# A change to a kernel

A Trainium2 kernel in Tile. Each change is traced through the code before it is run; then its result is given, and at the end why.

## The inputs

From the reference program:

~~~python
D_MODEL = 2048
BATCH = 1
SEQ = 256
DEPTH = 1
NUM_MIXERS = 2
N_GLA_LAYERS = (DEPTH + NUM_MIXERS - 1) // NUM_MIXERS
N_GDN_LAYERS = DEPTH // NUM_MIXERS
EPS = 1e-6
CHUNK = 64
PLE_DIM = 256
D_FF = ((8 * D_MODEL + 3 * 256 - 1) // (3 * 256)) * 256
GLA_HEADS = 4
GLA_DK = D_MODEL // (2 * GLA_HEADS)
GLA_DV = D_MODEL // GLA_HEADS
GLA_KEY_DIM = GLA_HEADS * GLA_DK
GLA_VAL_DIM = GLA_HEADS * GLA_DV
GLA_GATE_RANK = 16
GLA_GATE_NORM = 16.0
GLA_PROJ = 2 * GLA_KEY_DIM + 2 * GLA_VAL_DIM + 2 * GLA_GATE_RANK
GDN_QK_HEADS = D_MODEL // 128
GDN_V_HEADS = 2 * GDN_QK_HEADS
GDN_DK = 128
GDN_DV = 128
GDN_KEY_DIM = GDN_QK_HEADS * GDN_DK
GDN_VAL_DIM = GDN_V_HEADS * GDN_DV
GDN_CONV_DIM = 2 * GDN_KEY_DIM + GDN_VAL_DIM
CONV_W = 5
GDN_PROJ = GDN_CONV_DIM + GDN_VAL_DIM + 4 * GDN_V_HEADS
HEAD_DIM = 64
A_HEADS = 8
A_WIDTH = A_HEADS * HEAD_DIM
CHUNK_2 = 128
B_WIDTH = 768
CONV_WIDTH = 3
DILATION_PATTERNS = ((128, 1), (512, 4), (2048, 16))
D_FF_2 = 4 * D_MODEL
def setup_inputs(seed=0):
    out = dict(first_inputs(seed))
    for name, value in second_inputs(seed + 1).items():
        if name != "x":
            out[name + "_2"] = value
    return out
def setup_inputs(seed=0):
    import zlib
    import numpy as np
    out = dict(_drawn_inputs(seed))
    spreads = {}
    factors = {'ple_norm': 5.79,
     'attn_norm_2': 2.733,
     'q_norm_2': 44.828,
     'k_norm_2': 42.734,
     'mlp_norm_2': 11.393,
     'sgu_b_2': 4.743}
    for name, (base, spread) in spreads.items():
        noise = np.random.default_rng([zlib.crc32(name.encode()), seed]).standard_normal(out[name].shape)
        drawn = base * np.exp(spread * noise) if base else spread * noise
        out[name] = __import__('jax').numpy.asarray(drawn.astype(out[name].dtype))
    for name, factor in factors.items():
        out[name] = (out[name] * factor).astype(out[name].dtype)
    return out
~~~

## The kernel

This version passes the check below.

~~~python
from collections import deque
from contextlib import ExitStack
import concourse.bass as bass
import concourse.tile as tile
from concourse import mybir
from concourse._compat import with_exitstack
from concourse.masks import make_identity
F32 = mybir.dt.float32
F32R = mybir.dt.float32r
BF16 = mybir.dt.bfloat16
I32 = mybir.dt.int32
U8 = mybir.dt.uint8
AF = mybir.ActivationFunctionType
ALU = mybir.AluOpType
AX = mybir.AxisListType
PSUM = bass.MemoryType.PSUM
P = 128
T = 256
D = 2048
DFF = 5632
DFF2 = 8192
EPS = 1e-6
NEG = -1.0e30
LOOKAHEAD = 4
RAW_BUFS = 6
WAIT = 1
class Act:
    def __init__(self, nkt):
        self.nkt = nkt
        self.tiles = {}
        self.ready = [False] * nkt
@with_exitstack
def block_kernel(
    ctx: ExitStack,
    tc: tile.TileContext,
    x, p, mixer_norm, gla_w_in, gla_w_gate_up, gla_b_gate, gla_out_norm, gla_w_out,
    ffn_norm, ffn_w_in, ffn_w_out, ple_norm, ple_w_gate, ple_w_proj, final_norm,
    attn_norm_2, w_in_2, sgu_w_2, sgu_b_2, conv_w_2, q_norm_2, k_norm_2, w_out_2,
    mlp_norm_2, w_mlp_in_2, w_mlp_out_2, out,
):
    nc = tc.nc
    x, p, out = x[0], p[0, 0], out[0]
    gla_w_in, gla_w_out = gla_w_in[0], gla_w_out[0]
    ffn_w_in, ffn_w_out = ffn_w_in[0], ffn_w_out[0]
    ple_w_gate, ple_w_proj = ple_w_gate[0], ple_w_proj[0]
    w_in_2, w_out_2 = w_in_2[0], w_out_2[0]
    w_mlp_in_2, w_mlp_out_2 = w_mlp_in_2[0], w_mlp_out_2[0]
    const = ctx.enter_context(tc.tile_pool(name="const", bufs=1))
    small = ctx.enter_context(tc.tile_pool(name="small", bufs=20))
    slots = ctx.enter_context(tc.tile_pool(name="slots", bufs=33))
    rawp = ctx.enter_context(tc.tile_pool(name="rawp", bufs=RAW_BUFS))
    whp = ctx.enter_context(tc.tile_pool(name="whp", bufs=LOOKAHEAD + 1))
    wlp = ctx.enter_context(tc.tile_pool(name="wlp", bufs=LOOKAHEAD + 1))
    accp = ctx.enter_context(tc.tile_pool(name="accp", bufs=4, space=PSUM))
    auxp = ctx.enter_context(tc.tile_pool(name="auxp", bufs=4, space=PSUM))
    act = nc.scalar.activation
    vtt = nc.vector.tensor_tensor
    vts = nc.vector.tensor_scalar
    stt = nc.vector.scalar_tensor_tensor
    def slot(name, shape=(P, 1024), dtype=F32):
        return slots.tile(list(shape), dtype, tag="s", name=name)
    def aux(name="aux"):
        return auxp.tile([P, 512], F32, tag="aux", name=name)
    def sm(n, name="smt"):
        return small.tile([P, 64], F32, tag="sm", name=name)[:, 0:n]
    def a_tile(a, kt, part):
        key = (kt // 4, part)
        if key not in a.tiles:
            a.tiles[key] = slot(f"xt{'hl'[part]}", dtype=F32R)
        return a.tiles[key]
    def a_ap(a, kt, n, part):
        o = (kt % 4) * T
        return a_tile(a, kt, part)[:, o:o + n * T]
    def a_lhs(a, kt, tt, part):
        o = (kt % 4) * T + tt * P
        return a.tiles[kt // 4, part][:, o:o + P]
    def split_to(a, kt, n, src, gain=None):
        hi, lo = a_ap(a, kt, n, 0), a_ap(a, kt, n, 1)
        if gain is None:
            act(hi, src, AF.Copy)
            vtt(lo, src, hi.bitcast(F32), op=ALU.subtract)
        else:
            act(hi, src, AF.Copy, scale=gain)
            stt(lo, src, gain, hi.bitcast(F32), op0=ALU.mult, op1=ALU.subtract)
        for k in range(kt, kt + n):
            a.ready[k] = True
    def transpose_pair(a, kt, n, src, gains=None):
        pt = aux("trp")
        for i in range(n):
            for tt in range(2):
                o = i * T + tt * P
                nc.tensor.transpose(pt[:, o:o + P], src(kt + i, tt), ident)
        if gains is None:
            split_to(a, kt, n, pt[:, 0:n * T])
        else:
            for i in range(n):
                split_to(a, kt + i, 1, pt[:, i * T:(i + 1) * T], gains[kt + i])
    chunks = []
    state = {"load": 0, "split": 0, "tick": 0}
    deferred = deque()
    bg = deque()
    def defer(delay, fn):
        deferred.append((state["tick"] + delay, fn))
    def step_bg():
        for g in list(bg):
            try:
                if next(g) != WAIT:
                    return True
            except StopIteration:
                bg.remove(g)
                return True
        return False
    def run_deferred(force=False):
        done = False
        while deferred and (force or deferred[0][0] <= state["tick"]):
            _, fn = deferred.popleft()
            fn()
            done = True
            if force:
                break
        return done
    def need(cond):
        while not cond():
            if not run_deferred(True) and not step_bg():
                raise AssertionError("nothing left that would make the data")
    def tick():
        state["tick"] += 1
        run_deferred()
        step_bg()
    units = []
    def unit(segs, kts, a, evac, pre=None):
        n = sum(s[2] for s in segs)
        u = {"n": n, "a": a, "evac": evac, "chunks": [], "pre": pre}
        for i in range(0, len(kts), 2):
            c = {"segs": segs, "n": n, "kts": kts[i:i + 2]}
            u["chunks"].append(len(chunks))
            chunks.append(c)
        units.append(u)
    def emit_load(i):
        c = chunks[i]
        n = c["n"]
        raw = rawp.tile([P, 2, 512], F32, tag="raw", name="raw")
        o = 0
        r0 = c["kts"][0][1]
        for w, c0, wd in c["segs"]:
            nc.sync.dma_start(
                out=raw[:, :, o:o + wd],
                in_=w[r0:r0 + 2 * P, c0:c0 + wd].rearrange("(a q) n -> q a n", q=P),
            )
            o += wd
        c["raw"] = raw
    def emit_split(i):
        c = chunks[i]
        n = c["n"]
        raw = c.pop("raw")
        hi = whp.tile([P, 2, 512], F32R, tag="wh", name="wh")
        lo = wlp.tile([P, 2, 512], F32R, tag="wl", name="wl")
        act(hi[:, :, 0:n], raw[:, :, 0:n], AF.Copy)
        vtt(lo[:, :, 0:n], raw[:, :, 0:n], hi[:, :, 0:n].bitcast(F32), op=ALU.subtract)
        c["hi"], c["lo"] = hi, lo
    def advance(i):
        while state["split"] < min(i + 1, len(chunks)):
            while state["load"] < min(state["split"] + RAW_BUFS, len(chunks)):
                if state["load"] in before_load:
                    load_x_block(before_load[state["load"]])
                emit_load(state["load"])
                state["load"] += 1
            emit_split(state["split"])
            state["split"] += 1
    def run_unit(u):
        n, a = u["n"], u["a"]
        if u["pre"] is not None:
            u["pre"]()
        acc = [accp.tile([P, 512], F32, tag="acc", name="acc") for _ in range(2)]
        nch = len(u["chunks"])
        for ci, i in enumerate(u["chunks"]):
            c = chunks[i]
            for kt, _ in c["kts"]:
                need(lambda: a.ready[kt])
            advance(i + min(LOOKAHEAD, 1 + i))
            hi, lo = c.pop("hi"), c.pop("lo")
            for j, (kt, _) in enumerate(c["kts"]):
                first = ci == 0 and j == 0
                last = ci == nch - 1 and j == len(c["kts"]) - 1
                for tt in range(2):
                    o = acc[tt][:, 0:n]
                    nc.tensor.matmul(o, lhsT=a_lhs(a, kt, tt, 0), rhs=hi[:, j, 0:n],
                                     start=first, stop=False)
                    nc.tensor.matmul(o, lhsT=a_lhs(a, kt, tt, 0), rhs=lo[:, j, 0:n],
                                     start=False, stop=False)
                    nc.tensor.matmul(o, lhsT=a_lhs(a, kt, tt, 1), rhs=hi[:, j, 0:n],
                                     start=False, stop=last)
            if ci < nch - 1:
                tick()
        u["evac"]([t[:, 0:n] for t in acc])
        tick()
    def rsqrt_mean(ss, n, inv):
        m, s, y, t, r = (sm(n, nm) for nm in ("rm", "rs", "ry", "rt", "rr"))
        vts(m, ss, inv, EPS, op0=ALU.mult, op1=ALU.add)
        act(s, m, AF.Sqrt)
        nc.vector.reciprocal(y, s)
        vtt(t, y, y, op=ALU.mult)
        vtt(t, t, m, op=ALU.mult)
        vts(t, t, -0.5, 1.5, op0=ALU.mult, op1=ALU.add)
        vtt(r, y, t, op=ALU.mult)
        return r
    def sumsq(src, ss_col):
        act(junk[:, 0:src.shape[-1]], src, AF.Square, accum_out=ss_col)
    def token_scale(ss, nb):
        s = sm(2, "ssum")
        nc.vector.tensor_reduce(
            s, ss.rearrange("q (t b) -> q t b", b=nb), axis=AX.X, op=ALU.add)
        return rsqrt_mean(s, 2, 1.0 / D)
    hs = {}
    def h_ap(tt, c, w=512):
        return hs[tt, c // 2][:, (c % 2) * 512:(c % 2) * 512 + w]
    def h_src(kt, tt):
        return hs[tt, kt // 8][:, (kt % 8) * P:(kt % 8 + 1) * P]
    def defer_block(a, c, src, gains, late=0):
        defer(2 + late, lambda: transpose_pair(a, 4 * c, 2, src, gains))
        defer(3 + late, lambda: transpose_pair(a, 4 * c + 2, 2, src, gains))
    ctx.enter_context(tc.manual_schedule())
    ident = const.tile([P, P], F32, name="ident")
    junk = const.tile([P, 512], F32, name="junk")
    vec = const.tile([P, P], F32, name="vec")
    mixg = const.tile([P, 16], F32, name="mixg")
    make_identity(nc, ident)
    mrow = slot("mrow")
    nc.scalar.dma_start(out=mrow[0:16, 0:P], in_=mixer_norm[0].rearrange("(a q) -> a q", q=P))
    xs = {}
    for tt in range(2):
        for hf in range(2):
            xs[tt, hf] = slot("xs")
    def load_x_block(c):
        for tt in range(2):
            nc.sync.dma_start(
                out=xs[tt, c // 2][:, (c % 2) * 512:(c % 2 + 1) * 512],
                in_=x[tt * P:(tt + 1) * P, c * 512:(c + 1) * 512])
    load_x_block(0)
    before_load = {1: 1, 2: 2, 4: 3}
    wg = [slot("wg"), slot("wg")]
    vrow = slot("vrow")
    r = 0
    for z in range(2):
        nc.gpsimd.memset(wg[z][0:32, :], 0.0)
        nc.gpsimd.dma_start(out=wg[z][z * 16:(z + 1) * 16, :], in_=gla_w_gate_up[0, z])
    for v in (ffn_norm, ple_norm, attn_norm_2, mlp_norm_2):
        nc.gpsimd.dma_start(out=vrow[r:r + 16, 0:P], in_=v[0].rearrange("(a q) -> a q", q=P))
        r += 16
    nc.gpsimd.dma_start(out=vrow[64:80, 0:P], in_=gla_b_gate[0].rearrange("z (a q) -> (z a) q", q=P))
    nc.gpsimd.dma_start(out=vrow[80:84, 0:P], in_=gla_out_norm[0].rearrange("(a q) -> a q", q=P))
    nc.gpsimd.dma_start(out=vrow[84:92, 0:P], in_=sgu_b_2[0])
    for i in range(2):
        nc.gpsimd.dma_start(out=vrow[92:93, i * 64:(i + 1) * 64], in_=q_norm_2)
        nc.gpsimd.dma_start(out=vrow[93:94, i * 64:(i + 1) * 64], in_=k_norm_2)
    nc.gpsimd.dma_start(out=vrow[94:112, 0:P], in_=conv_w_2[0].rearrange("i (a q) -> (i a) q", q=P))
    G_FFN = [vec[:, k:k + 1] for k in range(0, 16)]
    G_PLE = [vec[:, k:k + 1] for k in range(16, 32)]
    G_ATT = [vec[:, k:k + 1] for k in range(32, 48)]
    G_MLP = [vec[:, k:k + 1] for k in range(48, 64)]
    B_GATE = [vec[:, k:k + 1] for k in range(64, 80)]
    G_OUT = [vec[:, 80 + k % 4:81 + k % 4] for k in range(16)]
    SGU_B = vec[:, 84:92]
    GQ, GK = vec[:, 92:93], vec[:, 93:94]
    CONV = [[vec[:, 94 + i * 6 + k:95 + i * 6 + k] for k in range(6)] for i in range(3)]
    gqk = const.tile([P, 1], F32, name="gqk")
    def transpose_consts():
        pt = aux("vt")
        nc.tensor.transpose(pt[:, 0:112], vrow[0:112, 0:P], ident[0:112, 0:112])
        nc.vector.tensor_copy(vec[:, 0:112], pt[:, 0:112])
        vts(gqk, GQ, GK, 0.125, op0=ALU.mult, op1=ALU.mult)
    x_a = Act(16)
    o_a = Act(16)
    f_a = Act(16)
    G_MIX = [mixg[:, k:k + 1] for k in range(16)]
    pt = aux("mt")
    nc.tensor.transpose(pt[:, 0:16], mrow[0:16, 0:P], ident[0:16, 0:16])
    nc.vector.tensor_copy(mixg, pt[:, 0:16])
    def x_src(kt, tt):
        return xs[tt, kt // 8][:, (kt % 8) * P:(kt % 8 + 1) * P]
    ss_x = sm(8, "ssx")
    def x_steps():
        for c in range(4):
            transpose_pair(x_a, 4 * c, 2, x_src, G_MIX)
            yield
            transpose_pair(x_a, 4 * c + 2, 2, x_src, G_MIX)
            yield
        for c in range(4):
            for tt in range(2):
                sumsq(xs[tt, c // 2][:, (c % 2) * 512:(c % 2 + 1) * 512],
                      ss_x[:, tt * 4 + c:tt * 4 + c + 1])
            if c % 2:
                yield
        st["r_x"] = token_scale(ss_x, 4)
        xs.clear()
        transpose_consts()
        yield
    st = {}
    qT = [slot("qT") for _ in range(2)]
    kT = [slot("kT") for _ in range(2)]
    TF, TP = {}, {}
    have = set()
    def evac_qk(parts):
        def f(acc):
            need(lambda: "r_x" in st)
            r_x = st["r_x"]
            stg = slot("stg")
            n = sum(w for _, _, w in parts)
            for tt in range(2):
                act(stg[:, tt * 512:tt * 512 + n], acc[tt], AF.Copy, scale=r_x[:, tt:tt + 1])
            def tr(kind, f0, o):
                def g():
                    if kind == "lr":
                        ptl = aux("lrt")
                        for tt in range(2):
                            nc.tensor.transpose(ptl[:, tt * P:(tt + 1) * P],
                                                stg[:, tt * 512:tt * 512 + P], ident)
                        lrT = const.tile([32, T], F32, name="lrT")
                        nc.scalar.copy(lrT, ptl[0:32, 0:T])
                        st["lrT"] = lrT
                    else:
                        ptq = aux("qkt")
                        for i in range(2):
                            for tt in range(2):
                                b = tt * 512 + o + i * P
                                nc.tensor.transpose(ptq[:, i * T + tt * P:i * T + (tt + 1) * P],
                                                    stg[:, b:b + P], ident)
                        dst = (qT if kind == "q" else kT)[f0 // 512]
                        d0 = (f0 % 512) // P * T
                        if kind == "q":
                            act(dst[:, d0:d0 + 512], ptq, AF.Copy, scale=0.0625)
                        else:
                            nc.vector.tensor_copy(dst[:, d0:d0 + 512], ptq)
                    have.add((kind, f0))
                return g
            o = 0
            for j, (kind, f0, w) in enumerate(parts):
                defer(1 + j, tr(kind, f0, o))
                o += w
        return f
    vs = {}
    def evac_v(c):
        def f(acc):
            for tt in range(2):
                if (tt, c // 2) not in vs:
                    vs[tt, c // 2] = slot("v")
                act(vs[tt, c // 2][:, (c % 2) * 512:(c % 2 + 1) * 512], acc[tt], AF.Copy,
                    scale=st["r_x"][:, tt:tt + 1])
            have.add(("v", c))
        return f
    sil = {}
    def evac_og(c):
        def f(acc):
            s = slot("sil")
            for tt in range(2):
                act(s[:, tt * 512:(tt + 1) * 512], acc[tt], AF.Silu, scale=st["r_x"][:, tt:tt + 1])
            sil[c] = s
        return f
    def gla_gate(hp):
        while "lrT" not in st:
            yield WAIT
        ab = []
        for z in range(2):
            g = slot("TF")
            TF[z, hp] = g
            a = slot("ab")
            ab.append(a)
            for hf in range(2):
                pg = aux("gk")
                for i in range(2):
                    dl = hp * 4 + hf * 2 + i
                    nc.tensor.matmul(pg[:, i * T:(i + 1) * T], lhsT=wg[z][0:32, dl * P:(dl + 1) * P],
                                     rhs=st["lrT"], start=True, stop=True)
                for i in range(2):
                    o = (hf * 2 + i) * T
                    b = B_GATE[z * 8 + hp * 4 + hf * 2 + i]
                    act(a[:, o:o + T], pg[:, i * T:(i + 1) * T], AF.Abs, bias=b)
                    vts(g[:, o:o + T], pg[:, i * T:(i + 1) * T], b, 0.0, op0=ALU.add, op1=ALU.min)
                yield
        for a in ab:
            act(a, a, AF.Exp, scale=-1.0)
        yield
        for a in ab:
            act(a, a, AF.Ln, bias=1.0)
        yield
        for z in range(2):
            vtt(TF[z, hp], TF[z, hp], ab[z], op=ALU.subtract)
        for z in range(2):
            act(TF[z, hp], TF[z, hp], AF.Exp, scale=0.0625)
        yield
    TP_OFF = {2: 0, 4: 512, 8: 768, 16: 896, 32: 960, 64: 992}
    def totals(z, hp, h):
        if h == 1:
            t = TF[z, hp]
        else:
            t = TP[z, hp][:, TP_OFF[h]:TP_OFF[h] + 1024 // h]
        return t.rearrange("q (a b) -> q a b", b=2)
    A_t = {}
    def gla_scores(hp, h, qf, qb, kf, kb):
        ptp = aux("gp")
        for hd in range(2):
            for jt in range(2):
                o = ptp[:, (hd * 2 + jt) * P:(hd * 2 + jt + 1) * P]
                it = 1 - jt if h == 128 else jt
                if h == 0:
                    runs = [(qf, kf, None)]
                elif h == 128:
                    runs = [(qf, kf, None) if jt == 0 else (qb, kb, None)]
                else:
                    runs = [(qf, kf, 1), (qb, kb, 0)]
                for qq, kk, s in runs:
                    for d in range(2):
                        b = (hd * 2 + d) * T
                        rhs, dst = qq[:, b + it * P:b + (it + 1) * P], o
                        if s is not None:
                            rhs = rhs.rearrange("q (a b h) -> q a b h", b=2, h=h)[:, :, s, :]
                            dst = o.rearrange("q (a b h) -> q a b h", b=2, h=h)[:, :, s, :]
                        nc.tensor.matmul(dst, lhsT=kk[:, b + jt * P:b + (jt + 1) * P], rhs=rhs,
                                         start=(d == 0), stop=(d == 1))
        return ptp
    def gla_levels(hp):
        while not all((kd, f0) in have for kd in "qk" for f0 in (hp * 512, hp * 512 + 256)):
            yield WAIT
        while (1, hp) not in TF:
            yield WAIT
        A = slot("A")
        A_t[hp] = A
        q, k = qT[hp], kT[hp]
        p0 = gla_scores(hp, 0, q, None, k, None)
        qf = slot("qf")
        vtt(qf, q, TF[0, hp], op=ALU.mult)
        for z in range(2):
            TP[z, hp] = slot("TP")
        yield
        act(A[:, 0:512], p0, AF.Copy, scale=2.0)
        kf = slot("kf")
        nc.scalar.copy(kf, k)
        qb, kb = q, k
        vtt(qb, q, TF[1, hp], op=ALU.mult)
        yield
        for h in (1, 2, 4, 8, 16, 32, 64, 128):
            pp = gla_scores(hp, h, qf, qb, kf, kb)
            if h < 64:
                for z in range(2):
                    t = totals(z, hp, h)
                    n = 1024 // (2 * h)
                    vtt(TP[z, hp][:, TP_OFF[2 * h]:TP_OFF[2 * h] + n], t[:, :, 0], t[:, :, 1],
                        op=ALU.mult)
            yield
            if h == 128:
                act(A[:, 512:1024], pp, AF.Copy)
                break
            sh = [P, 1024 // (2 * h), h]
            def half(tl, s):
                return tl.rearrange("q (a b h) -> q a b h", b=2, h=h)[:, :, s, :]
            def decay(tl, s, z):
                v = half(tl, s)
                vtt(v, v, totals(z, hp, h)[:, :, 1 - s:2 - s].to_broadcast(sh), op=ALU.mult)
            decay(qf, 1, 0)
            decay(qb, 0, 1)
            yield
            decay(kf, 0, 0)
            decay(kb, 1, 1)
            lv = h.bit_length() - 1
            nc.vector.copy_predicated(A[:, 0:512], gmask[:, lv * 512:(lv + 1) * 512], pp)
            yield
        for z in range(2):
            del TF[z, hp], TP[z, hp]
        st["lv", hp] = True
        yield
    os_ = {}
    r_os = {}
    def gla_av(hp):
        while ("lv", hp) not in st:
            yield WAIT
        A = A_t.pop(hp)
        os_[hp] = [slot("o") for _ in range(2)]
        sso = sm(4, "sso")
        for hd in range(2):
            while ("v", hp * 2 + hd) not in have:
                yield WAIT
            for it in range(2):
                po = aux("po")
                for jt in range(2):
                    o = (0 if jt == it else 512) + (hd * 2 + jt) * P
                    nc.tensor.matmul(po, lhsT=A[:, o:o + P],
                                     rhs=vs[jt, hp][:, hd * 512:(hd + 1) * 512],
                                     start=(jt == 0), stop=(jt == 1))
                yield
                i = it * 2 + hd
                nc.vector.tensor_copy(os_[hp][it][:, hd * 512:(hd + 1) * 512], po)
                sumsq(po, sso[:, i:i + 1])
        yield
        for tt in range(2):
            del vs[tt, hp]
        r_os[hp] = rsqrt_mean(sso, 4, 1.0 / 512)
        yield
    def gla_out(hp):
        for hd in range(2):
            c = hp * 2 + hd
            while c not in sil or hp not in r_os:
                yield WAIT
            s = sil.pop(c)
            for it in range(2):
                o = os_[hp][it][:, hd * 512:(hd + 1) * 512]
                i = it * 2 + hd
                stt(o, o, r_os[hp][:, i:i + 1], s[:, it * 512:(it + 1) * 512],
                    op0=ALU.mult, op1=ALU.mult)
            yield
            def src(kt, tt):
                b = (kt % 8) * P
                return os_[hp][tt][:, b:b + P]
            transpose_pair(o_a, 4 * c, 2, src, G_OUT)
            yield
            transpose_pair(o_a, 4 * c + 2, 2, src, G_OUT)
            yield
    KT = lambda kts, r0=0: [(k, r0 + k * P) for k in kts]
    K16 = KT(range(16))
    QC, KC, VC, OC, LC = 0, 1024, 2048, 4096, 6144
    W = gla_w_in
    unit([(W, KC, 512)], K16, x_a, evac_qk([("k", 0, 256), ("k", 256, 256)]))
    unit([(W, LC, 32), (W, QC, 256)], K16, x_a, evac_qk([("lr", 0, 32), ("q", 0, 256)]))
    unit([(W, QC + 256, 512)], K16, x_a, evac_qk([("q", 256, 256), ("q", 512, 256)]))
    unit([(W, QC + 768, 256), (W, KC + 512, 256)], K16, x_a,
         evac_qk([("q", 768, 256), ("k", 512, 256)]))
    unit([(W, KC + 768, 256)], K16, x_a, evac_qk([("k", 768, 256)]))
    for c in range(4):
        unit([(W, VC + c * 512, 512)], K16, x_a, evac_v(c))
    for c in range(4):
        unit([(W, OC + c * 512, 512)], K16, x_a, evac_og(c))
    def load_x():
        for tt in range(2):
            for hf in range(2):
                hs[tt, hf] = slot("h")
                nc.gpsimd.dma_start(out=hs[tt, hf], in_=x[tt * P:(tt + 1) * P, hf * 1024:(hf + 1) * 1024])
    def evac_res(a, gains, key, first=None, last=True):
        def make(c):
            def f(acc):
                if c == 0 and last:
                    st[key] = sm(8, key)
                for tt in range(2):
                    vtt(h_ap(tt, c), h_ap(tt, c), acc[tt], op=ALU.add)
                if last:
                    for tt in range(2):
                        sumsq(h_ap(tt, c), st[key][:, tt * 4 + c:tt * 4 + c + 1])
                    defer_block(a, c, h_src, gains)
                    if c == 3:
                        st["r_" + key] = token_scale(st[key], 4)
            return f
        return make
    ev = evac_res(f_a, G_FFN, "ssf")
    for c in range(4):
        unit([(gla_w_out, c * 512, 512)], K16, o_a, ev(c), pre=load_x if c == 0 else None)
    def hidden_src(tl):
        def src(kt, tt):
            b = tt * 512 + (kt % 4) * P
            return tl[:, b:b + P]
        return src
    def ffn_blocks(a, b0, nb):
        for b in range(nb):
            box = {}
            def ev_gate(acc, box=box):
                s = slot("sg")
                for tt in range(2):
                    act(s[:, tt * 512:(tt + 1) * 512], acc[tt], AF.Silu,
                        scale=st["r_ssf"][:, tt:tt + 1])
                box["s"] = s
            def ev_up(acc, box=box, b=b):
                s = box["s"]
                for tt in range(2):
                    o = s[:, tt * 512:(tt + 1) * 512]
                    stt(o, acc[tt], st["r_ssf"][:, tt:tt + 1], o, op0=ALU.mult, op1=ALU.mult)
                defer_block(a, b, hidden_src(s), None)
            col = (b0 + b) * 512
            unit([(ffn_w_in, col, 512)], K16, f_a, ev_gate)
            unit([(ffn_w_in, DFF + col, 512)], K16, f_a, ev_up)
    p_a = Act(16)
    ps_ = {}
    for half, (b0, nb) in enumerate(((0, 6), (6, 5))):
        ha = Act(nb * 4)
        ffn_blocks(ha, b0, nb)
        ev = evac_res(p_a, G_PLE, "ssp", last=half == 1)
        for c in range(4):
            unit([(ffn_w_out, c * 512, 512)], KT(range(nb * 4), b0 * 512), ha, ev(c))
    e_a = Act(2)
    def load_p():
        t = slot("p")
        nc.gpsimd.dma_start(out=t.rearrange("q (t n) -> q t n", t=2)[:, :, 0:T],
                            in_=p.rearrange("(t q) n -> q t n", q=P))
        fnb = [slot("fnb") for _ in range(2)]
        for i in range(2):
            nc.gpsimd.dma_start(out=fnb[i],
                                in_=final_norm[i * 1024:(i + 1) * 1024].partition_broadcast(P))
        st["fnb"] = fnb
        defer(4, lambda: transpose_pair(e_a, 0, 2, lambda kt, tt: t[:, tt * 512 + kt * P:tt * 512 + (kt + 1) * P]))
    units[-1]["pre"] = load_p
    q_a = Act(16)
    def ev_proj(c):
        def f(acc):
            t = slot("pp")
            for tt in range(2):
                act(t[:, tt * 512:(tt + 1) * 512], acc[tt], AF.Copy)
            st["pp", c] = t
        return f
    def ev_ple(c):
        def f(acc):
            if c == 0:
                st["s1"], st["s2"] = sm(8, "s1"), sm(8, "s2")
            t = st.pop(("pp", c))
            sg = slot("sgm")
            fb = st["fnb"][c // 2][:, (c % 2) * 512:(c % 2 + 1) * 512]
            for tt in range(2):
                o = sg[:, tt * 512:(tt + 1) * 512]
                act(o, acc[tt], AF.Sigmoid, scale=st["r_ssp"][:, tt:tt + 1])
            for tt in range(2):
                o = sg[:, tt * 512:(tt + 1) * 512]
                h = h_ap(tt, c)
                vtt(o, o, t[:, tt * 512:(tt + 1) * 512], op=ALU.mult)
                vtt(h, h, o, op=ALU.add)
                sumsq(h, st["s1"][:, tt * 4 + c:tt * 4 + c + 1])
            for tt in range(2):
                h = h_ap(tt, c)
                vtt(h, h, fb, op=ALU.mult)
                sumsq(h, st["s2"][:, tt * 4 + c:tt * 4 + c + 1])
            defer_block(q_a, c, h_src, G_ATT, 3)
            if c == 3:
                r1 = token_scale(st["s1"], 4)
                s2 = sm(2, "ssum")
                nc.vector.tensor_reduce(
                    s2, st["s2"].rearrange("q (t b) -> q t b", b=4), axis=AX.X, op=ALU.add)
                vtt(s2, s2, r1, op=ALU.mult)
                vtt(s2, s2, r1, op=ALU.mult)
                r2 = rsqrt_mean(s2, 2, 1.0 / D)
                rr = sm(2, "rr2")
                vtt(rr, r1, r2, op=ALU.mult)
                st["r1"], st["rr2"] = r1, rr
        return f
    for c in range(4):
        unit([(ple_w_proj, c * 512, 512)], KT(range(2)), e_a, ev_proj(c))
        unit([(ple_w_gate, c * 512, 512)], K16, p_a, ev_ple(c))
    n_block1 = len(units)
    y_a = Act(16)
    reg = {}
    def reg_ap(kind, tt, o, w):
        if (kind, tt) not in reg:
            reg[kind, tt] = slot(kind)
        return reg[kind, tt][:, o:o + w]
    REGIONS = [("u", 0, 512), ("av", 512, 1024), ("bb", 1024, 1792), ("bc", 1792, 2560),
               ("bx", 2560, 3328), ("q", 3328, 4096), ("k", 4096, 4864), ("vv", 4864, 5632)]
    def ev_in2(c0, n, then=None):
        def f(acc):
            rr = st["rr2"]
            for tt in range(2):
                sc = rr[:, tt:tt + 1]
                for kind, a, b in REGIONS:
                    lo, hi = max(a, c0), min(b, c0 + n)
                    if lo >= hi:
                        continue
                    src = acc[tt][:, lo - c0:hi - c0]
                    if kind == "bx":
                        z = reg_ap("bc", tt, lo - a, hi - lo)
                        stt(z, src, sc, z, op0=ALU.mult, op1=ALU.mult)
                    elif kind == "u":
                        m = st["mix"][:, tt * 512:(tt + 1) * 512]
                        stt(m, src, sc, m, op0=ALU.mult, op1=ALU.mult)
                    else:
                        act(reg_ap(kind, tt, lo - a, hi - lo), src, AF.Copy, scale=sc)
            have.add(("in2", c0))
            if then is not None:
                then()
        return f
    amask = {}
    def make_masks():
        dif = slot("dif", dtype=I32)
        tmp = slot("tmpi", dtype=I32)
        am = slot("amask", shape=(P, 2048), dtype=BF16)
        nc.gpsimd.iota(dif[:, 0:P], pattern=[[-1, P]], base=0, channel_multiplier=1)
        nc.gpsimd.iota(dif[:, P:384], pattern=[[-1, T]], base=P, channel_multiplier=1)
        yield
        for pi, step in ((1, 4), (2, 16)):
            m = am[:, pi * 384:(pi + 1) * 384]
            vts(tmp[:, 0:384], dif[:, 0:384], step - 1, None, op0=ALU.bitwise_and)
            vts(m, tmp[:, 0:384], 0, NEG, op0=ALU.not_equal, op1=ALU.mult)
        nc.vector.memset(am[:, 0:384], 0.0)
        yield
        for pi in range(3):
            m = am[:, pi * 384:(pi + 1) * 384]
            nc.gpsimd.affine_select(out=m[:, 0:P], in_=m[:, 0:P], compare_op=ALU.is_ge, fill=NEG,
                                    base=0, pattern=[[-1, P]], channel_multiplier=1)
            nc.gpsimd.affine_select(out=m[:, P:384], in_=m[:, P:384], compare_op=ALU.is_ge, fill=NEG,
                                    base=P, pattern=[[-1, T]], channel_multiplier=1)
        nc.gpsimd.affine_select(out=am[:, P:384], in_=am[:, P:384], compare_op=ALU.is_ge, fill=NEG,
                                base=0, pattern=[[1, T]], channel_multiplier=-1)
        amask["m"] = am
        yield
    def attention():
        rn = {}
        for kd in "qk":
            ssh = sm(24, "ssh")
            for tt in range(2):
                sq = slot("sq")
                src = reg[kd, tt][:, 0:768]
                act(sq[:, 0:768], src, AF.Square)
                yield
                nc.vector.tensor_reduce(ssh[:, tt * 12:(tt + 1) * 12],
                                        sq[:, 0:768].rearrange("q (h d) -> q h d", d=64),
                                        axis=AX.X, op=ALU.add)
            yield
            rn[kd] = rsqrt_mean(ssh, 24, 1.0 / 64)
            yield
        tq = {kd: [slot(kd + "h"), slot(kd + "h")] for kd in "qk"}
        for kd in "qk":
            for tt in range(2):
                s3 = reg[kd, tt][:, 0:768].rearrange("q (h d) -> q h d", d=64)
                vtt(s3, s3, rn[kd][:, tt * 12:(tt + 1) * 12].unsqueeze(2).to_broadcast([P, 12, 64]),
                    op=ALU.mult)
                yield
        for pr in range(3):
            for kd in "qk":
                pt = aux("qkh")
                for i in range(2):
                    for tt in range(2):
                        f0 = (pr * 2 + i) * P
                        nc.tensor.transpose(pt[:, i * T + tt * P:i * T + (tt + 1) * P],
                                            reg[kd, tt][:, f0:f0 + P], ident)
                dst = tq[kd][pr // 2][:, (pr % 2) * 512:(pr % 2 + 1) * 512]
                if kd == "q":
                    act(dst, pt, AF.Copy, scale=gqk)
                else:
                    nc.vector.tensor_copy(dst, pt)
            yield
        for kd in "qk":
            for tt in range(2):
                del reg[kd, tt]
        negm, den = sm(24, "negm"), sm(24, "den")
        yt = [slot("y0"), slot("y1")]
        pipe = {}
        while ("in2", 4864) not in have or ("in2", 5376) not in have:
            yield WAIT
        def s_scores(h):
            b, o = (h % 2) * 64, (h // 2) % 4 * T
            q, k = (tq[kd][h // 8][b:b + 64, o:o + T] for kd in "qk")
            pt = aux("sc")
            nc.tensor.matmul(pt[:, 0:P], lhsT=q[:, 0:P], rhs=k[:, 0:P], start=True, stop=True)
            nc.tensor.matmul(pt[:, P:384], lhsT=q[:, P:T], rhs=k, start=True, stop=True)
            pipe["sc", h] = pt
        def s_mask(h):
            pi = h // 4
            e = slot("e")[:, 0:384]
            vtt(e, pipe.pop(("sc", h))[:, 0:384], amask["m"][:, pi * 384:(pi + 1) * 384], op=ALU.add)
            nc.vector.tensor_reduce(negm[:, h:h + 1], e[:, 0:P], axis=AX.X, op=ALU.max, negate=True)
            nc.vector.tensor_reduce(negm[:, 12 + h:13 + h], e[:, P:384], axis=AX.X, op=ALU.max,
                                    negate=True)
            pipe["e", h] = e
        def s_exp(h):
            e = pipe["e", h]
            act(e[:, 0:P], e[:, 0:P], AF.Exp, bias=negm[:, h:h + 1], accum_out=den[:, h:h + 1])
            act(e[:, P:384], e[:, P:384], AF.Exp, bias=negm[:, 12 + h:13 + h],
                accum_out=den[:, 12 + h:13 + h])
        def s_tr(h):
            e = pipe.pop(("e", h))
            pt = aux("eT")
            for i in range(3):
                nc.tensor.transpose(pt[:, i * P:(i + 1) * P], e[:, i * P:(i + 1) * P], ident)
            eT = slot("eTs")[:, 0:384]
            nc.scalar.copy(eT, pt[:, 0:384])
            pipe["eT", h] = eT
        def s_av(h):
            eT = pipe.pop(("eT", h))
            po = aux("oh")
            v = [reg["vv", tt][:, h * 64:(h + 1) * 64] for tt in range(2)]
            nc.tensor.matmul(po[:, 0:64], lhsT=eT[:, 0:P], rhs=v[0], start=True, stop=True)
            nc.tensor.matmul(po[:, 64:P], lhsT=eT[:, P:T], rhs=v[0], start=True, stop=False)
            nc.tensor.matmul(po[:, 64:P], lhsT=eT[:, T:384], rhs=v[1], start=False, stop=True)
            n = 8 if h < 8 else 4
            dst = yt[h // 8][:, 0:2 * n * 64].rearrange("q (t h d) -> q t h d", t=2, d=64)
            nc.vector.tensor_copy(dst[:, :, h % 8, :], po[:, 0:P].rearrange("q (t d) -> q t d", t=2))
        stages = [s_scores, s_mask, s_exp, s_tr, s_av]
        for s in range(12 + len(stages) - 1):
            for j in reversed(range(len(stages))):
                if 0 <= s - j < 12:
                    stages[j](s - j)
            yield
        lse, mx, al, sa, wt = sm(24, "lse"), sm(8, "mx"), sm(24, "al"), sm(8, "sa"), sm(24, "wt")
        act(lse, den, AF.Ln)
        vtt(lse, lse, negm, op=ALU.subtract)
        v4 = lambda t: t.rearrange("q (t g s) -> q t g s", t=2, g=3)
        w4 = lambda t: t.rearrange("q (t s) -> q t s", t=2)
        vtt(w4(mx), v4(lse)[:, :, 0, :], v4(lse)[:, :, 1, :], op=ALU.max)
        vtt(w4(mx), w4(mx), v4(lse)[:, :, 2, :], op=ALU.max)
        for g in range(3):
            vtt(v4(al)[:, :, g, :], v4(lse)[:, :, g, :], w4(mx), op=ALU.subtract)
        act(al, al, AF.Exp)
        yield
        vtt(w4(sa), v4(al)[:, :, 0, :], v4(al)[:, :, 1, :], op=ALU.add)
        vtt(w4(sa), w4(sa), v4(al)[:, :, 2, :], op=ALU.add)
        for g in range(3):
            vtt(v4(wt)[:, :, g, :], v4(den)[:, :, g, :], w4(sa), op=ALU.mult)
        nc.vector.reciprocal(wt, wt)
        vtt(wt, wt, al, op=ALU.mult)
        yield
        for i, n in ((0, 8), (1, 4)):
            t = yt[i][:, 0:2 * n * 64].rearrange("q (t h d) -> q t h d", t=2, d=64)
            w = wt.rearrange("q (t h) -> q t h", t=2)[:, :, i * 8:i * 8 + n]
            vtt(t, t, w.unsqueeze(3).to_broadcast([P, 2, n, 64]), op=ALU.mult)
            yield
        def y_src(kt, tt):
            pr = kt - 10
            n = 8 if pr < 4 else 4
            b = tt * n * 64 + (pr % 4) * P
            return yt[pr // 4][:, b:b + P]
        for kt in (10, 12, 14):
            transpose_pair(y_a, kt, 2, y_src)
            yield
    def conv():
        zt = slot("zt")
        nc.vector.memset(zt[:, 0:4], 0.0)
        nc.vector.memset(zt[:, 260:264], 0.0)
        tmp = slot("ctmp")
        for k in range(6):
            pt = aux("cv")
            for i, kind in enumerate(("bc", "bb")):
                for tt in range(2):
                    nc.tensor.transpose(pt[:, i * T + tt * P:i * T + (tt + 1) * P],
                                        reg[kind, tt][:, k * P:(k + 1) * P], ident)
            z = zt[:, (k % 2) * 260:(k % 2) * 260 + 260]
            t = tmp[:, (k % 2) * 512:(k % 2) * 512 + T]
            act(z[:, 4:260], pt[:, 0:T], AF.Copy)
            act(t, pt[:, 0:T], AF.Copy, scale=CONV[2][k])
            yield
            stt(t, z[:, 3:259], CONV[1][k], t, op0=ALU.mult, op1=ALU.add)
            stt(t, z[:, 2:258], CONV[0][k], t, op0=ALU.mult, op1=ALU.add)
            vtt(t, t, pt[:, T:512], op=ALU.mult)
            yield
            split_to(y_a, 4 + k, 1, t)
        yield
        for kind in ("bc", "bb"):
            for tt in range(2):
                del reg[kind, tt]
    def sgu_weights():
        w = slot("sguw")
        nc.gpsimd.dma_start(out=w.rearrange("q (h j) -> q h j", h=8),
                            in_=sgu_w_2[0].rearrange("h i j -> i h j"))
        for _ in range(2):
            yield
        nc.gpsimd.affine_select(out=w, in_=w, compare_op=ALU.is_ge, fill=0.0, base=0,
                                pattern=[[0, 8], [-1, P]], channel_multiplier=1)
        for _ in range(3):
            yield
        wt = slot("sguT")
        for b in range(2):
            pt = aux("sgt")
            for i in range(4):
                h = b * 4 + i
                nc.tensor.transpose(pt[:, i * P:(i + 1) * P], w[:, h * P:(h + 1) * P], ident)
            nc.scalar.copy(wt[:, b * 512:(b + 1) * 512], pt)
            yield
        st["sguT"] = wt
    def sgu():
        mix = slot("mix")
        for tt in range(2):
            pt = aux("sgm")
            for h in range(8):
                nc.tensor.matmul(pt[:, h * 64:(h + 1) * 64], lhsT=st["sguT"][:, h * P:(h + 1) * P],
                                 rhs=reg["av", tt][:, h * 64:(h + 1) * 64], start=True, stop=True)
            yield
            vtt(mix[:, tt * 512:(tt + 1) * 512].rearrange("q (h d) -> q h d", d=64),
                pt.rearrange("q (h d) -> q h d", d=64),
                SGU_B.unsqueeze(2).to_broadcast([P, 8, 64]), op=ALU.add)
            yield
        st["mix"] = mix
        del st["sguT"]
    def y_done():
        mix = st["mix"]
        def src(kt, tt):
            return mix[:, tt * 512 + kt * P:tt * 512 + (kt + 1) * P]
        defer_block(y_a, 0, src, None)
    def in2(c0, n, then=None, pre=None):
        unit([(w_in_2, c0, n)], K16, q_a, ev_in2(c0, n, then), pre)
    for i in range(3):
        in2(3328 + i * 512, 512, (lambda: bg.append(attention())) if i == 2 else None)
    in2(4864, 512)
    in2(5376, 256)
    for i in range(4):
        in2(1024 + i * 512, 512)
    in2(3072, 256, lambda: bg.append(conv()))
    in2(512, 512, lambda: bg.append(sgu()))
    last_u = {}
    def ev_u(acc):
        need(lambda: "mix" in st)
        ev_in2(0, 512, y_done)(acc)
    unit([(w_in_2, 0, 512)], K16, q_a, ev_u)
    m_a = Act(16)
    def ev_out2(c):
        def f(acc):
            if c == 0:
                st["ssm"] = sm(8, "ssm")
            for tt in range(2):
                h = h_ap(tt, c)
                stt(h, h, st["r1"][:, tt:tt + 1], acc[tt], op0=ALU.mult, op1=ALU.add)
            for tt in range(2):
                sumsq(h_ap(tt, c), st["ssm"][:, tt * 4 + c:tt * 4 + c + 1])
            defer_block(m_a, c, h_src, G_MLP)
            if c == 3:
                st["r_m"] = token_scale(st["ssm"], 4)
        return f
    for c in range(4):
        unit([(w_out_2, c * 512, 512)], KT([10, 11, 12, 13, 14, 15, 4, 5, 6, 7, 8, 9, 0, 1, 2, 3]),
             y_a, ev_out2(c))
    def mlp_blocks(a, b0, nb):
        for b in range(nb):
            def ev_h(acc, b=b):
                s = slot("rl")
                for tt in range(2):
                    act(s[:, tt * 512:(tt + 1) * 512], acc[tt], AF.Relu,
                        scale=st["r_m"][:, tt:tt + 1])
                for tt in range(2):
                    o = s[:, tt * 512:(tt + 1) * 512]
                    vtt(o, o, o, op=ALU.mult)
                defer_block(a, b, hidden_src(s), None)
            unit([(w_mlp_in_2, (b0 + b) * 512, 512)], K16, m_a, ev_h)
    def ev_final(c, last):
        def f(acc):
            for tt in range(2):
                h = h_ap(tt, c)
                vtt(h, h, acc[tt], op=ALU.add)
                if last:
                    nc.sync.dma_start(out=out[tt * P:(tt + 1) * P, c * 512:(c + 1) * 512], in_=h)
        return f
    for half in range(2):
        ha = Act(32)
        mlp_blocks(ha, half * 8, 8)
        for c in range(4):
            unit([(w_mlp_out_2, c * 512, 512)], KT(range(32), half * 4096), ha,
                 ev_final(c, half == 1))
    gm_t = slot("gmask", shape=(P, 4096), dtype=U8)
    gmask = gm_t
    ji, ii = slot("ji", dtype=I32), slot("ii", dtype=I32)
    nc.gpsimd.iota(ji[:, 0:P], pattern=[[0, P]], base=0, channel_multiplier=1)
    nc.gpsimd.iota(ii[:, 0:P], pattern=[[1, P]], base=0, channel_multiplier=0)
    def level_masks():
        vtt(ji[:, 0:P], ji[:, 0:P], ii[:, 0:P], op=ALU.bitwise_xor)
        for lv in range(7):
            for r4 in range(4):
                o = lv * 512 + r4 * P
                vts(gm_t[:, o:o + P], ji[:, 0:P], 1 << lv, None, op0=ALU.is_ge)
            if lv % 2:
                yield
    bg.append(x_steps())
    bg.append(level_masks())
    for hp in range(2):
        bg.append(gla_gate(hp))
    for hp in range(2):
        bg.append(gla_levels(hp))
    for job in (gla_av, gla_out):
        for hp in range(2):
            bg.append(job(hp))
    for i, u in enumerate(units):
        if i == n_block1 - 4:
            bg.append(make_masks())
            bg.append(sgu_weights())
        run_unit(u)
_INS = ["x", "p", "mixer_norm", "gla_w_in", "gla_w_gate_up", "gla_b_gate", "gla_out_norm",
        "gla_w_out", "ffn_norm", "ffn_w_in", "ffn_w_out", "ple_norm", "ple_w_gate", "ple_w_proj",
        "final_norm", "attn_norm_2", "w_in_2", "sgu_w_2", "sgu_b_2", "conv_w_2", "q_norm_2",
        "k_norm_2", "w_out_2", "mlp_norm_2", "w_mlp_in_2", "w_mlp_out_2"]
_OUTS = [((1, 256, 2048), "float32")]
def kernel(**inputs):
    import numpy as _np
    import concourse.bacc as _bacc
    import concourse.tile as _tile
    from concourse import mybir as _mybir
    from concourse.bass_utils import run_bass_kernel_spmd as _run
    nc = _bacc.Bacc("TRN2", target_bir_lowering=False, num_devices=1)
    arrays, args = {}, []
    for name in _INS:
        a = _np.ascontiguousarray(inputs[name])
        arrays[f"in_{name}_dram"] = a
        args.append(nc.dram_tensor(f"in_{name}_dram", a.shape, _mybir.dt.from_np(a.dtype), kind="ExternalInput").ap())
    for i, (shape, dtype) in enumerate(_OUTS):
        dt = _mybir.dt.from_np(_np.dtype(dtype))
        args.append(nc.dram_tensor(f"out_{i}_dram", shape, dt, kind="ExternalOutput").ap())
    with _tile.TileContext(nc) as tc:
        block_kernel(tc, *args)
    r = _run(nc, [arrays], core_ids=[0])
    got = tuple(r.results[0][f"out_{i}_dram"] for i in range(len(_OUTS)))
    return got[0]
~~~

## The check

Each version is built for the chip and then run in the instruction-level simulator with its race detector on. The run must end, and the outputs must be finite and agree with the reference within bounds. A version can fail by a data race, a semaphore race, a deadlock, NaN or inf, wrong values, a read of memory that it has not written, or a refusal by the build. The simulator fills memory that was never written with NaN and refuses most reads of bytes that still belong to an earlier tile. Tile gives a tile its slot at its first write; tiles of one tag take their slots in the order in which the code first writes them, while other ready work may be reordered; a deadlock over slots is found when the kernel is built. The race detector takes semaphore waits and drains, with what follows from them, as order. Queue order serves between TensorE's matmuls and transposes, except in the row-tile case below; on another engine it does not order a compute instruction's write after an earlier compute instruction's read, whatever the distance. It also counts as data races, when nothing orders them, two engines on one PSUM bank and 32-partition quadrant, reads included; two matmuls from different row tiles of one tiling mode into one bank and quadrant; and two Pool instructions in which different Q7 cores both read or both write the same 16 partitions, the cores being counted from each operand's start partition. A wait on an engine's compute instruction covers its earlier compute instructions. Most reads of SBUF or PSUM bytes last written under another tensor's name are refused, padding included.

## Change 1, to the kernel above

~~~diff
--- before.py
+++ after.py
@@ -224,6 +224,8 @@
     junk = const.tile([P, 512], F32, name="junk")
     vec = const.tile([P, P], F32, name="vec")
     mixg = const.tile([P, 16], F32, name="mixg")
+    nc.vector.memset(junk[:, 0:1], 1.0)
+    act(junk[:, 1:2], junk[:, 0:1], AF.Sqrt)
     make_identity(nc, ident)
     mrow = slot("mrow")
     nc.scalar.dma_start(out=mrow[0:16, 0:P], in_=mixer_norm[0].rearrange("(a q) -> a q", q=P))
@@ -280,17 +282,16 @@
         return xs[tt, kt // 8][:, (kt % 8) * P:(kt % 8 + 1) * P]
     ss_x = sm(8, "ssx")
     def x_steps():
-        for c in range(4):
-            transpose_pair(x_a, 4 * c, 2, x_src, G_MIX)
-            yield
-            transpose_pair(x_a, 4 * c + 2, 2, x_src, G_MIX)
-            yield
-        for c in range(4):
+        def squares(c):
             for tt in range(2):
                 sumsq(xs[tt, c // 2][:, (c % 2) * 512:(c % 2 + 1) * 512],
                       ss_x[:, tt * 4 + c:tt * 4 + c + 1])
-            if c % 2:
-                yield
+        transpose_pair(x_a, 0, 2, x_src, G_MIX)
+        for k in range(1, 8):
+            transpose_pair(x_a, 2 * k, 2, x_src, G_MIX)
+            yield
+            if k % 2:
+                squares(k // 2)
         st["r_x"] = token_scale(ss_x, 4)
         xs.clear()
         transpose_consts()
@@ -379,15 +380,17 @@
                 yield
         for a in ab:
             act(a, a, AF.Exp, scale=-1.0)
-        yield
+            yield
         for a in ab:
             act(a, a, AF.Ln, bias=1.0)
-        yield
+            yield
         for z in range(2):
             vtt(TF[z, hp], TF[z, hp], ab[z], op=ALU.subtract)
+            yield
         for z in range(2):
             act(TF[z, hp], TF[z, hp], AF.Exp, scale=0.0625)
-        yield
+            yield
+        st["decay", hp] = True
     TP_OFF = {2: 0, 4: 512, 8: 768, 16: 896, 32: 960, 64: 992}
     def totals(z, hp, h):
         if h == 1:
@@ -421,7 +424,7 @@
     def gla_levels(hp):
         while not all((kd, f0) in have for kd in "qk" for f0 in (hp * 512, hp * 512 + 256)):
             yield WAIT
-        while (1, hp) not in TF:
+        while ("decay", hp) not in st:
             yield WAIT
         A = slot("A")
         A_t[hp] = A
~~~

### Trace

1. The diff, hunk by hunk.
 - Setup: `nc.vector.memset(junk[:, 0:1], 1.0)` and `act(junk[:, 1:2], junk[:, 0:1], AF.Sqrt)`; both touch the const tile `junk`.
 - `x_steps`: the first trip now makes two transpose pairs. The squares of block c follow pair 2c+1, one step later. Touches `xs`, `x_a`, `ss_x`, `junk`, tag `aux`.
 - `gla_gate`: yields move inside four loops, and `st["decay", hp]` is set at the end. Touches `TF` and `ab` (tag `s`).
 - `gla_levels`: the wait changes from `(1, hp) not in TF` to `("decay", hp) not in st`.

2. Setup pair. Is the Sqrt input written? The memset in the line above writes column 0 under the name `junk`. The output is column 1, disjoint from the input, in SBUF, fp32, with finite value 1. Nothing reads column 1. The next writers of `junk` are the ACT writes in `sumsq`. ACT's earlier read of column 0 needs ordering before that write, and queue order alone does not serve. Tile tracks WAR and WAW by tile access and makes the waits. By the Trainium skill's ScalarE page, a function missing from the active set gives garbage, but the compiler back end places the load before each activation. The result is unused, so this line can only move a table load.

3. First trip of `x_steps`. In `run_unit`, `need(lambda: a.ready[kt])` comes before `advance`, so the first step runs with only `load_x_block(0)` issued. Does the enlarged step read an unloaded block? It makes kts 0,1 and, for k=1, kts 2,3. `x_src` gives columns up to 4·128 = 512, exactly block 0. It then yields. `advance(0 + min(4, 1))` loads chunks 0 to 5 before the first split, and `before_load = {1: 1, 2: 2, 4: 3}` issues blocks 1, 2 and 3 there. Only after that does `tick()` run the second step: `squares(0)` on block 0, then k=2, kts 4,5 of block 1. One more pair in the first step would have read unwritten columns; this one stops in time.

4. Middle and last trips. k=3 gives kts 6,7, a yield, then `squares(1)`. k=5 gives `squares(2)`. k=7 gives kts 14,15, a yield, then `squares(3)`. Pairs 0 to 7 cover 16 kts. Calls c = 0..3 fill `ss_x` columns c and 4+c, all eight, before `token_scale(ss_x, 4)`. `xs.clear()` follows the last read.
 Ticks: the forced step is step 1, and the seven in-unit ticks run steps 2 to 8. Step 8 holds `squares(3)`, `r_x` and `transpose_consts()`. Chunk ci needs pair ci, and pair ci+1 is already made by then. `evac_qk` asks for `r_x` and finds it, so `vec` is written before `B_GATE` is read.

5. PSUM for the first step: two `aux` tiles, each transposed and read by `split_to` before the next is made. The pool has four. Each bank's ACT and DVE readers are on different engines; Tile's bank tracking serializes them. No tile is held across the yield, so this closes.

6. Gate order. Can `gla_levels` see half-made decays? `step_bg` takes the first generator in list order that does not return WAIT: gate 0, gate 1, then levels 0. A gate waits only for `lrT`. The last yield is after the z=1 Exp; the next resume sets `st["decay", hp]`, hits StopIteration and is removed. The flag is therefore always set and the wait cannot hang. `while (1, hp) not in TF` was weaker; the new wait is stronger. Each `ab` tile still goes matmul result, Abs, Exp, Ln, subtract; each `TF` goes min, subtract, Exp. No other job touches them between yields.

7. The added yields make later jobs run later, so does the slot pool (33) still hold? After unit 0's evacuation, old and new `x_steps` both have one step left, the stop. Old: 12 steps with 11 taken; new: 9 with 8 taken. `level_masks` takes 4 more, ticks 9 to 12. `lrT` comes at tick 16.
 Gates take 13 steps each instead of 8: ticks 16 to 41. Levels take 26 each: 42 to 67 and 68 to 93. `gla_av(0)` takes 94 to 100, and `gla_av(1)` begins at 101. Unit u evacuates after tick 8u+7, and unit 12 ends at tick 104.

8. Live slots in that timeline.
 - Start: `xs` 4, `x_a` 8, `wg` 2, `vrow`, `mrow`, `gmask`, `ji`, `ii`: 19.
 - Gates: `x_a` 8, q/k 4, `TF` 4, `ab` 2, `wg` 2, `gmask` 1, `stg` 1: 22.
 - Levels 0: `x_a` 8, q/k 4, `TF` 4, `A`, `qf`, `kf`, `TP` 2 (5 in all), `gmask` 1, `v` up to 4 from tick 63, `stg` 1: 27.
 - Levels 1: `x_a` 8, both `A`, q, k, `qf`, `kf`, `TF` 2, `TP` 2, `gmask`, `v` 4, `sil` 2: 25.
 - Av 0: `x_a` 8, `A` 2, `v` 4, `sil` 3, `o` 2: 19.
 All are below 33.

9. Unit 13. `pre` runs `load_x`, 4 `h` slots, before `need`. The last matmuls on `x_a` are already written, so those 8 slots can free without a later instruction. Live: `A` 1, `v` 2, `o` 4, `sil` 4, `h` 4. `need` then forces the remaining three steps of `gla_av(1)` and the `gla_out` jobs. `o_a` adds 8 as `sil` shrinks, at most about 24 together. The forced steps wait on `sil` and `r_os`, supplied by finished units or earlier jobs in the list, so `nothing left that would make the data` is not reached. `vs[tt, hp]` and `A_t` still exist when read.

10. The `sm` tag has 20 buffers. Live during this stretch are `ss_x` or `r_x`, `sso`, five temporaries in `rsqrt_mean`, and two `r_os`: under ten. The jobs after unit 16 start with all GLA jobs drained, as the `need` calls and ticks of unit 13 ran `gla_out(1)` to its stop. The `po` tile held over a yield in `gla_av` meets no four-deep holder of `aux`; one live at a time plus deferred pairs fits four.

11. Weighing. The arithmetic per tile is unchanged and every read keeps its producer. The riskiest new access is the k=1 transpose in the first forced step; it is closed by `load_x_block(0)`, whose 512 columns end at kt 3. The next risk, slot pressure from the ten extra steps, peaks near 27 of 33. No fault is found, and the forecast is a pass.

Verdict before the run: it passes the check (chance of passing: 94 in 100).

### Result

The version passed the check.

## Why change 1 passed

A near version produced NaN or inf:

~~~text
NonfiniteError: trp_156 has 32768 nan elements, 100%
~~~

From that version to this one:

~~~diff
--- before.py
+++ after.py
@@ -290,6 +290,5 @@
         for k in range(1, 8):
             transpose_pair(x_a, 2 * k, 2, x_src, G_MIX)
-            if k > 1:
-                yield
+            yield
             if k % 2:
                 squares(k // 2)
@@ -382,13 +381,15 @@
         for a in ab:
             act(a, a, AF.Exp, scale=-1.0)
-        yield
+            yield
         for a in ab:
             act(a, a, AF.Ln, bias=1.0)
-        yield
+            yield
         for z in range(2):
             vtt(TF[z, hp], TF[z, hp], ab[z], op=ALU.subtract)
+            yield
         for z in range(2):
             act(TF[z, hp], TF[z, hp], AF.Exp, scale=0.0625)
-        yield
+            yield
+        st["decay", hp] = True
     TP_OFF = {2: 0, 4: 512, 8: 768, 16: 896, 32: 960, 64: 992}
     def totals(z, hp, h):
@@ -424,5 +425,5 @@
         while not all((kd, f0) in have for kd in "qk" for f0 in (hp * 512, hp * 512 + 256)):
             yield WAIT
-        while (1, hp) not in TF:
+        while ("decay", hp) not in st:
             yield WAIT
         A = slot("A")
~~~

The easiest place to break is the enlarged first step of `x_steps`. `need(lambda: a.ready[kt])` forces it before `advance`, when only `load_x_block(0)` has been issued. Pair 0 and the `k` = 1 pair read kts 0 to 3, which are columns 0 to 511 of `xs[tt, 0]`, exactly block 0. The unconditional `yield` then stops the generator. `advance(1)` issues blocks 1, 2 and 3 with chunks 1, 2 and 4, and only the following tick makes the `k` = 2 pair.

The near version had `if k > 1:` before that `yield`. Its forced step ran on through `squares(0)` to the `k` = 2 pair, which transposes kts 4 and 5 from block 1 before any DMA had been written for it. Tile cannot make a read wait for a write that comes later in the code. The transposed tile `trp` was therefore NaN. The message's 32768 elements equal 128 × 256, the region one `split_to` reads with a gain, `pt[:, i * T:(i + 1) * T]`, likely kt 4's.

The rule comes from the code's order of reads and loads, together with the check's NaN fill of unwritten memory.

The gate's extra yields are safe because `step_bg` serves both gates before the levels, and `st["decay", hp]` is set after the last Exp.

The trace in hindsight. Step 3 decided it: it placed the first step's last column at 512, found the loads inside `advance`, and said one more pair "would have read unwritten columns", which is what the near version's NaN shows. The recounts hold: 8 of 9 steps taken after unit 0, 13 steps per gate, 26 per levels job, and a listed peak of 27 of 33 slots. The pass settles the doubts about slot pressure and the `decay` wait in the simulator; behaviour on a chip is not run.

To carry over. When yields are moved in a generator that is forced before the loads are issued, list which blocks the first resume reads up to its first `yield`, and check that each one's DMA is already written in the code.
